# A change to a kernel

A Trainium2 kernel in Tile. Each change is traced through the code before it is run; then its result is given, and at the end why.

## The inputs

From the reference program:

~~~python
D_MODEL = 2048
BATCH = 1
SEQ = 256
DEPTH = 1
CHUNK = 64
Q_BLOCK = 128
ATT_HEADS = 4
ATT_HEAD_DIM = 128
ATT_V_DIM = 2 * ATT_HEAD_DIM
ATT_WIDTH = ATT_HEADS * ATT_V_DIM
ROPE_THETA = 10000.0
CONV_CH = D_MODEL - ATT_WIDTH
CONV_WIDTH = 31
QK_COLS = ATT_HEADS * 2 * ATT_HEAD_DIM
IN_COLS = 2 * QK_COLS + ATT_WIDTH + 2 * CONV_CH
MIX_WIDTH = ATT_WIDTH + CONV_CH
FFN_HIDDEN = int(math.ceil(8 * D_MODEL / 3 / 256) * 256)
EPS = 1e-6
LN_EPS = 1e-5
kernel_name = "hybrid_diffattn_conformerconv_block"
_drawn_inputs = setup_inputs
def setup_inputs(seed: int = 0) -> dict:
    key = jax.random.key(seed)
    ks = jax.random.split(key, 20)
    f32 = jnp.float32
    L = DEPTH
    d = ATT_HEAD_DIM
    nrm = lambda k, shape, s: jax.random.normal(k, shape, f32) * s
    return {
        "x": jax.random.normal(ks[0], (BATCH, SEQ, D_MODEL), f32),
        "norm1_g": 1.0 + nrm(ks[1], (L, D_MODEL), 0.02),
        "w_in": nrm(ks[2], (L, D_MODEL, IN_COLS), D_MODEL ** -0.5),
        "q_norm_g": 1.0 + nrm(ks[3], (L, d), 0.02),
        "k_norm_g": 1.0 + nrm(ks[4], (L, d), 0.02),
        "lambda_q1": nrm(ks[5], (L, d), 0.1),
        "lambda_k1": nrm(ks[6], (L, d), 0.1),
        "lambda_q2": nrm(ks[7], (L, d), 0.1),
        "lambda_k2": nrm(ks[8], (L, d), 0.1),
        "subln_g": 1.0 + nrm(ks[9], (L, ATT_V_DIM), 0.02),
        "conv_w": nrm(ks[10], (L, CONV_WIDTH, 1, CONV_CH), CONV_WIDTH ** -0.5),
        "conv_b": nrm(ks[11], (L, CONV_CH), 0.02),
        "conv_ln_g": 1.0 + nrm(ks[12], (L, CONV_CH), 0.02),
        "conv_ln_b": nrm(ks[13], (L, CONV_CH), 0.02),
        "w_out": nrm(ks[14], (L, MIX_WIDTH, D_MODEL), MIX_WIDTH ** -0.5),
        "norm2_g": 1.0 + nrm(ks[15], (L, D_MODEL), 0.02),
        "w_gate": nrm(ks[16], (L, D_MODEL, FFN_HIDDEN), D_MODEL ** -0.5),
        "w_up": nrm(ks[17], (L, D_MODEL, FFN_HIDDEN), D_MODEL ** -0.5),
        "w_down": nrm(ks[18], (L, FFN_HIDDEN, D_MODEL), FFN_HIDDEN ** -0.5),
    }
def setup_inputs(seed=0):
    import zlib
    import numpy as np
    out = dict(_drawn_inputs(seed))
    spreads = {}
    factors = {'norm1_g': 2.857,
     'q_norm_g': 5.88,
     'k_norm_g': 5.66,
     'lambda_k2': 3.823,
     'subln_g': 5.333,
     'conv_b': 3.369,
     'conv_ln_g': 6.362,
     'conv_ln_b': 7.004,
     'norm2_g': 4.373}
    for name, (base, spread) in spreads.items():
        noise = np.random.default_rng([zlib.crc32(name.encode()), seed]).standard_normal(out[name].shape)
        drawn = base * np.exp(spread * noise) if base else spread * noise
        out[name] = __import__('jax').numpy.asarray(drawn.astype(out[name].dtype))
    for name, factor in factors.items():
        out[name] = (out[name] * factor).astype(out[name].dtype)
    return out
~~~

## The kernel

This version passes the check below. Lines that stand in the diff are not repeated here, as marked.

~~~python
import math
from collections import deque
from contextlib import ExitStack
import numpy as np
import concourse.bass as bass
import concourse.tile as tile
from concourse import mybir
from concourse.masks import make_identity
from concourse._compat import with_exitstack
F32 = mybir.dt.float32
F32R = mybir.dt.float32r
AF = mybir.ActivationFunctionType
ALU = mybir.AluOpType
AX = mybir.AxisListType
P = 128
D = 2048
S = 256
NM = S // P
CHUNK = 64
H = 4
DH = 128
E = 2 * DH
CC = 1024
NCT = CC // P
W = 31
FF = 5632
KD = D // P
N = 512
EPS = 1e-6
LN_EPS = 1e-5
LAMBDA_INIT = 0.8 - 0.6 * math.exp(0.0)
# ... lines 32 to 40 stand in the diff
    ang = np.arange(S, dtype=np.float32)[:, None] * inv[None, :].astype(np.float32)
    c, s = np.cos(ang), np.sin(ang)
    return np.ascontiguousarray(
        np.stack([np.concatenate([c, c], -1), np.concatenate([-s, s], -1)], 1).astype(np.float32)
    )
@with_exitstack
def tile_block(
    ctx: ExitStack,
    tc: tile.TileContext,
    x, norm1_g, w_in, q_norm_g, k_norm_g, lambda_q1, lambda_k1, lambda_q2, lambda_k2,
    subln_g, conv_w, conv_b, conv_ln_g, conv_ln_b, w_out, norm2_g, w_gate, w_up, w_down,
    rope, out,
):
    nc = tc.nc
    PSUM = bass.MemoryType.PSUM
    act, dve, pool, pe, sp = nc.scalar, nc.vector, nc.gpsimd, nc.tensor, nc.sync
    const = ctx.enter_context(tc.tile_pool(name="const", bufs=1))
    lhs = ctx.enter_context(tc.tile_pool(name="lhs", bufs=KD))
    wp = ctx.enter_context(tc.tile_pool(name="wp", bufs=4))
    small = ctx.enter_context(tc.tile_pool(name="small", bufs=4))
    prestack = ExitStack()
    pre = prestack.enter_context(tc.tile_pool(name="pre", bufs=2))
# ... lines 63 to 71 stand in the diff
    pool.memset(neghalf, -0.5)
    NR = KD + KD + 2 + 3 * NCT
    rows = const.tile([NR, P], F32, tag="rows", name="rows")
    r0 = 0
    at = {}
    for key, src, n in (
        ("g1", norm1_g, KD), ("g2", norm2_g, KD), ("sg", subln_g, 2),
        ("cb", conv_b, NCT), ("lg", conv_ln_g, NCT), ("lb", conv_ln_b, NCT),
    ):
        act.dma_start(out=rows[r0 : r0 + n, :], in_=src.rearrange("o (k p) -> (o k) p", p=P))
        at[key] = r0
        r0 += n
    cols = const.tile([P, NR], F32, tag="cols", name="cols")
    ps = aux_ps.tile([P, N], F32, tag="aux", name="ps_cols")
    pe.transpose(ps[:, :NR], rows, ident[:NR, :NR])
    act.copy(cols, ps[:, :NR])
    def col(key, k):
        return cols[:, at[key] + k : at[key] + k + 1]
    cw = const.tile([P, NCT, W], F32, tag="cw", name="cw")
    gcs = {}
    neg_lam = const.tile([P, 1], F32, tag="neg_lam", name="neg_lam")
    def late_constants():
# ... lines 94 to 100 stand in the diff
            pool.dma_start(out=rt[m], in_=rope[m * P : (m + 1) * P])
        for i, g in enumerate((q_norm_g, k_norm_g)):
            pool.dma_start(out=gb[:, i, :], in_=g.partition_broadcast(P).rearrange("p o d -> p (o d)"))
        for i, v in enumerate((lambda_q1, lambda_k1, lambda_q2, lambda_k2)):
            pool.dma_start(out=lamv[:, i, :], in_=v.partition_broadcast(P).rearrange("p o d -> p (o d)"))
        pw = aux_ps.tile([P, N], F32, tag="aux", name="ps_cw")
        for ct in range(NCT):
            pe.transpose(pw[:, ct * W : (ct + 1) * W], cw_rows[ct * P // N][:, ct * P % N : ct * P % N + P], ident[:W, :W])
        act.copy(cw.rearrange("p c w -> p (c w)"), pw[:, : NCT * W])
        pool.tensor_scalar(cols[:, at["sg"] : at["sg"] + 2], cols[:, at["sg"] : at["sg"] + 2],
                           1.0 - LAMBDA_INIT, 0.0, ALU.mult, ALU.add)
        pool.tensor_scalar(gb[:, 0, :], gb[:, 0, :], 1.0 / math.sqrt(DH), 0.0, ALU.mult, ALU.add)
        for i, key in enumerate("qk"):
            for m in range(NM):
                t = const.tile([P, 2, DH], F32, tag=f"gcs{key}{m}", name=f"gcs{key}{m}")
                pool.tensor_tensor(t[:, 0, :], rt[m][:, 0, :], gb[:, i, :], ALU.mult)
                hd = DH // 2
                pool.tensor_tensor(t[:, 1, :hd], rt[m][:, 1, :hd], gb[:, i, hd:], ALU.mult)
                pool.tensor_tensor(t[:, 1, hd:], rt[m][:, 1, hd:], gb[:, i, :hd], ALU.mult)
                gcs[key, m] = t
        lp = pre.tile([P, 2, DH], F32, tag="wt", name="lp")
        for i in range(2):
            pool.tensor_tensor(lp[:, i, :], lamv[:, 2 * i, :], lamv[:, 2 * i + 1, :], ALU.mult)
        ls = const.tile([P, 2], F32, tag="ls", name="ls")
        dve.tensor_reduce(ls, lp, AX.X, ALU.add)
        le = const.tile([P, 2], F32, tag="le", name="le")
        act.activation(le, ls, AF.Exp)
        pool.tensor_tensor(neg_lam, le[:, 1:2], le[:, 0:1], ALU.subtract)
        pool.tensor_scalar(neg_lam, neg_lam, 1.0, -LAMBDA_INIT, ALU.mult, ALU.add)
    def rsqrt_mean(dst, ss, n, eps):
        k = dst.shape[-1]
        t = small.tile([P, 8], F32, tag="rsq", name="rsq")
        pool.tensor_scalar(t[:, :k], ss, 1.0 / n, eps, ALU.mult, ALU.add)
        pool.tensor_tensor(dst, t[:, :k], neghalf[:, :k], ALU.pow)
    def lhs_pair(pfx, k):
        hi = lhs.tile([P, S], F32R, tag="lhi", name=f"{pfx}hi{k}")
        lo = lhs.tile([P, S], F32R, tag="llo", name=f"{pfx}lo{k}")
        return hi, lo
    def split_scaled(pair, src, scale):
# ... lines 140 to 172 stand in the diff
        ks = list(ks)
        bkey = bkey if bkey is not None else ("b", len(chunks))
        for i in range(0, len(ks), NK):
            part = ks[i : i + NK]
# ... lines 177 to 260 stand in the diff
        if k == 0:
            dve.tensor_scalar(y[:, ct, :], src, wk, col("cb", ct), ALU.mult, ALU.add)
# ... lines 263 to 285 stand in the diff
            r = small.tile([P, 1], F32, tag="lnr", name="lnr")
            rsqrt_mean(r, mv[:, 1:2], 1.0, LN_EPS)
# ... lines 288 to 304 stand in the diff
                    lo = pre.tile([P, S], F32R, tag="mclo", name=f"mclo{ct}", bufs=NCT)
# ... lines 306 to 321 stand in the diff
                square_sum(ps[m][:, j * DH : (j + 1) * DH], ss[:, j : j + 1], scale=rstd1[m])
# ... lines 323 to 331 stand in the diff
            hd = DH // 2
            bc = lambda ap, n: ap.unsqueeze(1).to_broadcast([P, G, n])
            dve.tensor_tensor(t1, qn, bc(tab[:, 0, :], DH), ALU.mult)
# ... lines 335 to 348 stand in the diff
            for c in range(2):
# ... lines 350 to 372 stand in the diff
        pe.transpose(pt[:, 2, :], wts[1][:, P:], ident)
# ... lines 374 to 395 stand in the diff
                pe.transpose(pt[:, e, m * P : (m + 1) * P], atts[m][:, e * P : (e + 1) * P], ident)
        for e in range(2):
# ... lines 398 to 407 stand in the diff
    def out_done(n, ps):
# ... lines 409 to 414 stand in the diff
            for m in range(NM):
# ... lines 416 to 442 stand in the diff
                for m in range(NM):
                    c = (2 * t + i) * P
                    pe.transpose(pt[:, i, m * P : (m + 1) * P], aa[m][:, c : c + P], ident)
            hi = fp.tile([P, 2, S], F32R, tag="ahi", name="ahi", bufs=FGROUPS[0] * 2)
            lo = fp.tile([P, 2, S], F32R, tag="alo", name="alo", bufs=FGROUPS[0] * 2)
            act.copy(hi, pt)
# ... lines 449 to 483 stand in the diff
            block(w_gate, j * N, range(KD), fh, silu_done)
            block(w_up, j * N, range(KD), fh, lambda ps, j=j: up_done(j, ps))
# ... lines 486 to 498 stand in the diff
    "lambda_k2", "subln_g", "conv_w", "conv_b", "conv_ln_g", "conv_ln_b", "w_out", "norm2_g",
    "w_gate", "w_up", "w_down",
]
_FLAT = {"x": (S, D), "w_in": (D, 5120), "w_out": (D, D), "w_gate": (D, FF), "w_up": (D, FF), "w_down": (FF, D)}
def kernel(**inputs):
    import concourse.bacc as _bacc
    from concourse.bass_utils import run_bass_kernel_spmd as _run
    nc = _bacc.Bacc("TRN2", target_bir_lowering=False, num_devices=1)
    arrays, args = {}, []
    given = {name: np.asarray(inputs[name]) for name in _INS}
    given["rope"] = rope_constants()
    for name, a in given.items():
        a = np.ascontiguousarray(a.reshape(_FLAT.get(name, a.shape)))
# ... lines 512 to 518 stand in the diff
~~~

## The check

Each version is built for the chip and then run in the instruction-level simulator with its race detector on. The run must end, and the outputs must be finite and agree with the reference within bounds. A version can fail by a data race, a semaphore race, a deadlock, NaN or inf, wrong values, a read of memory that it has not written, or a refusal by the build. The simulator fills memory that was never written with NaN and refuses most reads of bytes that still belong to an earlier tile. Tile gives a tile its slot at its first write; tiles of one tag take their slots in the order in which the code first writes them, while other ready work may be reordered; a deadlock over slots is found when the kernel is built.

## Change 1, to the kernel above

~~~diff
--- before.py
+++ after.py
@@ -32,9 +32,13 @@
 THETA = 10000.0
 MASKED = -3.0e38
 NK = 2
+DEBUG = 1
 AHEAD = 3
-KTILE_US = 1.28
-TAP_US = 0.337
+RAW_BUFS = 5
+HL_BUFS = 4
+KTILE_US = 1.29
+TAP_US = 0.396
+LO_US = 0.568
 FGROUPS = (6, 5)
 def rope_constants():
     inv = np.float32(THETA) ** (-np.arange(0, DH, 2, dtype=np.float32) / np.float32(DH))
@@ -63,9 +67,6 @@
     acc_ps = ctx.enter_context(tc.tile_pool(name="acc", bufs=4, space=PSUM))
     aux_ps = ctx.enter_context(tc.tile_pool(name="aux", bufs=4, space=PSUM))
     h = [const.tile([P, D], F32, tag=f"h{m}", name=f"h{m}") for m in range(NM)]
-    def load_x(c):
-        for m in range(NM):
-            sp.dma_start(out=h[m][:, c * N : (c + 1) * N], in_=x[m * P : (m + 1) * P, c * N : (c + 1) * N])
     ident = const.tile([P, P], F32, tag="ident", name="ident")
     make_identity(nc, ident)
     neghalf = const.tile([P, 8], F32, tag="neghalf", name="neghalf")
@@ -94,7 +95,7 @@
         cw_rows = [pre.tile([W, N], F32, tag="va", name="cw_rows") for _ in range(CC // N)]
         for i in range(CC // N):
             pool.dma_start(out=cw_rows[i], in_=conv_w.rearrange("o w i c -> (o w i) c")[:, i * N : (i + 1) * N])
-        rt = [pre.tile([P, 2, DH], F32, tag="pr", name="rt") for _ in range(NM)]
+        rt = [pre.tile([P, 2, DH], F32, tag="pr", name="rt", bufs=4) for _ in range(NM)]
         gb = pre.tile([P, 2, DH], F32, tag="p1", name="gb")
         lamv = pre.tile([P, 4, DH], F32, tag="vb", name="lamv")
         for m in range(NM):
@@ -140,33 +141,23 @@
         hi, lo = pair
         act.activation(hi, src, AF.Copy, scale=scale)
         dve.scalar_tensor_tensor(lo, src, scale, hi.bitcast(F32), ALU.mult, ALU.subtract)
+    running = []
+    def start(gen):
+        running.append(gen)
+    def resume():
+        for g in list(running):
+            if next(g, StopIteration) is StopIteration:
+                running.remove(g)
     side = deque()
     credit = [0.0]
     def spend(us):
         credit[0] -= us
     def run_side():
-        credit[0] = min(credit[0] + NK * KTILE_US, NK * KTILE_US)
+        credit[0] = min(credit[0] + KTILE_US, KTILE_US)
         while side and credit[0] > 0:
             us, fn = side.popleft()
             spend(us)
             fn()
-    def drain_side():
-        print('left', len(side))
-        while side:
-            side.popleft()[1]()
-    def split_chunk(w, k0, nk, c0):
-        raw = wp.tile([P, NK, N], F32, tag="raw", name="raw", bufs=5)
-        parts = [(c0, N)] if isinstance(c0, int) else c0
-        o = 0
-        for c, n in parts:
-            sp.dma_start(out=raw[:, :nk, o : o + n],
-                         in_=w[k0 * P : (k0 + nk) * P, c : c + n].rearrange("(k p) n -> p k n", p=P))
-            o += n
-        hi = wp.tile([P, NK, N], F32R, tag="whi", name="whi")
-        lo = wp.tile([P, NK, N], F32R, tag="wlo", name="wlo")
-        act.copy(hi[:, :nk, :], raw[:, :nk, :])
-        dve.tensor_tensor(lo[:, :nk, :], raw[:, :nk, :], hi[:, :nk, :].bitcast(F32), ALU.subtract)
-        return hi, lo
     chunks = []
     before = {}
     def block(w, c0, ks, xs, done=None, bkey=None, first=True, last=True):
@@ -177,84 +168,118 @@
             end = i + NK >= len(ks)
             chunks.append(dict(w=w, k0=part[0], nk=len(part), c0=c0, xs=xs, bkey=bkey,
                                first=first and i == 0, last=last and end, done=done if end else None))
+    def split_chunk(w, k0, nk, c0, **_):
+        raw = wp.tile([P, NK, N], F32, tag="raw", name="raw", bufs=RAW_BUFS)
+        parts = [(c0, N)] if isinstance(c0, int) else c0
+        o = 0
+        for c, n in parts:
+            sp.dma_start(out=raw[:, :nk, o : o + n],
+                         in_=w[k0 * P : (k0 + nk) * P, c : c + n].rearrange("(k p) n -> p k n", p=P))
+            o += n
+        hi = wp.tile([P, NK, N], F32R, tag="whi", name="whi", bufs=HL_BUFS)
+        lo = wp.tile([P, NK, N], F32R, tag="wlo", name="wlo", bufs=HL_BUFS)
+        act.copy(hi[:, :nk, :], raw[:, :nk, :])
+        dve.tensor_tensor(lo[:, :nk, :], raw[:, :nk, :], hi[:, :nk, :].bitcast(F32), ALU.subtract)
+        spend(LO_US * nk)
+        return hi, lo
+    def operand(xs, k):
+        while (pair := xs(k)) is None:
+            if DEBUG: print("late", k, len(side))
+            while side:
+                side.popleft()[1]()
+            resume()
+        return pair
     accs = {}
+    def multiply(c, hi, lo):
+        key = c["bkey"]
+        if c["first"]:
+            accs[key] = [acc_ps.tile([P, N], F32, tag="acc", name="acc") for _ in range(NM)]
+        ps = accs[key]
+        for j in range(c["nk"]):
+            xhi, xlo = operand(c["xs"], c["k0"] + j)
+            st = c["first"] and j == 0
+            en = c["last"] and j == c["nk"] - 1
+            for m in range(NM):
+                ms = slice(m * P, (m + 1) * P)
+                pe.matmul(ps[m], xhi[:, ms], hi[:, j, :], start=st, stop=False)
+                pe.matmul(ps[m], xhi[:, ms], lo[:, j, :], start=False, stop=False)
+                pe.matmul(ps[m], xlo[:, ms], hi[:, j, :], start=False, stop=en)
+            resume()
+            run_side()
+        if c["done"]:
+            start(c["done"](ps))
     def run_chunks():
         ready = deque()
         n = len(chunks)
-        for i in range(n + AHEAD):
-            if i in before:
-                before[i]()
-            if i < n:
-                c = chunks[i]
-                ready.append(split_chunk(c["w"], c["k0"], c["nk"], c["c0"]))
-            if i < AHEAD:
-                continue
-            c = chunks[i - AHEAD]
-            hi, lo = ready.popleft()
-            key = c["bkey"]
-            if c["first"]:
-                accs[key] = [acc_ps.tile([P, N], F32, tag="acc", name="acc") for _ in range(NM)]
-            ps = accs[key]
-            for j in range(c["nk"]):
-                xhi, xlo = c["xs"](c["k0"] + j)
-                for m in range(NM):
-                    ms = slice(m * P, (m + 1) * P)
-                    st = c["first"] and j == 0
-                    en = c["last"] and j == c["nk"] - 1
-                    pe.matmul(ps[m], xhi[:, ms], hi[:, j, :], start=st, stop=False)
-                    pe.matmul(ps[m], xhi[:, ms], lo[:, j, :], start=False, stop=False)
-                    pe.matmul(ps[m], xlo[:, ms], hi[:, j, :], start=False, stop=en)
-            if c["done"]:
-                c["done"](ps)
-            spend(NK * 0.6)
-            run_side()
+        i = 0
+        for t in range(n):
+            while i < min(n, t + 1 + lead(t)):
+                if i in before:
+                    before[i]()
+                ready.append(split_chunk(**chunks[i]))
+                i += 1
+            multiply(chunks[t], *ready.popleft())
+        while running:
+            resume()
     xT = {}
     rstd1 = [const.tile([P, 1], F32, tag=f"rstd1_{m}", name=f"rstd1_{m}") for m in range(NM)]
-    ss1 = [small.tile([P, D // N], F32, tag=f"ss1_{m}", name=f"ss1_{m}", bufs=1) for m in range(NM)]
+    ss1 = [small.tile([P, KD // NK], F32, tag=f"ss1_{m}", name=f"ss1_{m}", bufs=1) for m in range(NM)]
     def square_sum(src, accum, **kw):
         junk = pre.tile([P, N], F32, tag="junk", name="junk", bufs=1)
         act.activation(junk[:, : src.shape[-1]], src, AF.Square, accum_out=accum, **kw)
+    def x_load(c):
+        cs = slice(c * NK * P, (c + 1) * NK * P)
+        for m in range(NM):
+            sp.dma_start(out=h[m][:, cs], in_=x[m * P : (m + 1) * P, cs])
     def x_chunk(c):
-        load_x(c)
-        for k in range(c * N // P, (c + 1) * N // P):
+        for k in range(c * NK, (c + 1) * NK):
             ps = aux_ps.tile([P, N], F32, tag="aux", name="ps_x")
             for m in range(NM):
                 pe.transpose(ps[:, m * P : (m + 1) * P], h[m][:, k * P : (k + 1) * P], ident)
             xT[k] = lhs_pair("x", k)
             split_scaled(xT[k], ps[:, :S], col("g1", k))
-        for m in range(NM):
-            square_sum(h[m][:, c * N : (c + 1) * N], ss1[m][:, c : c + 1])
-    def x_norm():
+    def x_squares():
+        for c in range(KD // NK):
+            for m in range(NM):
+                square_sum(h[m][:, c * NK * P : (c + 1) * NK * P], ss1[m][:, c : c + 1])
+            if c % 2:
+                yield
         for m in range(NM):
             ss = small.tile([P, 1], F32, tag="ss1", name="ss1")
             dve.tensor_reduce(ss, ss1[m], AX.X, ALU.add)
             rsqrt_mean(rstd1[m], ss, D, EPS)
     NB = N // P
+    HN = N // 2
     upad = [pre.tile([P, NB, S + W - 1], F32, tag=f"upad{b}", name=f"upad{b}", bufs=1) for b in range(CC // N)]
     for b in range(CC // N):
         pool.memset(upad[b][:, :, : W - 1], 0.0)
     y = pre.tile([P, NCT, S], F32, tag="y", name="y", bufs=1)
-    HN = N // 2
     def glu_done(b, ps):
+        yield
+        sig = []
+        for m in range(NM):
+            sig.append(pre.tile([P, HN], F32, tag="p1", name="sig"))
+            act.activation(sig[m], ps[m][:, :HN], AF.Sigmoid, scale=rstd1[m])
+        yield
         us = []
         for m in range(NM):
-            sig = pre.tile([P, HN], F32, tag="sig", name="sig")
-            act.activation(sig, ps[m][:, :HN], AF.Sigmoid, scale=rstd1[m])
-            u = pre.tile([P, HN], F32, tag="u", name="u")
-            dve.scalar_tensor_tensor(u, ps[m][:, HN:], rstd1[m], sig, ALU.mult, ALU.mult)
+            u = pre.tile([P, HN], F32, tag="wt", name="u")
+            dve.scalar_tensor_tensor(u, ps[m][:, HN:], rstd1[m], sig[m], ALU.mult, ALU.mult)
             us.append(u)
+        spend(0.7)
+        yield
         pt = aux_ps.tile([P, 2, S], F32, tag="aux", name="ps_u")
         for j in range(2):
             for m in range(NM):
                 pe.transpose(pt[:, j, m * P : (m + 1) * P], us[m][:, j * P : (j + 1) * P], ident)
         c0 = 2 * b
         act.copy(upad[c0 // NB][:, c0 % NB : c0 % NB + 2, W - 1 :], pt)
-        spend(0.7)
+        yield
         for k in range(W):
             for ct in (c0, c0 + 1):
                 side.append((TAP_US, lambda k=k, ct=ct: tap(k, ct)))
         if b % 2:
-            side.append((1.2, lambda: conv_back(b // 2)))
+            side.append((0.0, lambda: start(conv_back(b // 2))))
     def tap(k, ct):
         src = upad[ct // NB][:, ct % NB, k : k + S]
         wk = cw[:, ct, k : k + 1]
@@ -263,23 +288,27 @@
         else:
             dve.scalar_tensor_tensor(y[:, ct, :], src, wk, y[:, ct, :], ALU.mult, ALU.add)
     ytok = {}
-    stats = {}
-    def conv_back(b):
-        for m in range(NM):
-            pt = aux_ps.tile([P, N], F32, tag="aux", name="ps_y")
-            for i in range(N // P):
-                pe.transpose(pt[:, i * P : (i + 1) * P], y[:, b * (N // P) + i, m * P : (m + 1) * P], ident)
-            if m not in stats:
-                stats[m] = pre.tile([P, 2, dve.BN_STATS_DIM], F32, tag=f"stats{m}", name=f"stats{m}", bufs=1)
-            dve.bn_stats(stats[m][:, b, :], pt)
-            yt = upad[b].rearrange("p c s -> p (c s)")[:, m * N : (m + 1) * N]
-            act.copy(yt, pt)
-            ytok[m, b] = yt
-        if b == 1:
-            layer_norm()
+    stats = [small.tile([P, 2, dve.BN_STATS_DIM], F32, tag=f"stats{m}", name=f"stats{m}", bufs=1) for m in range(NM)]
     mixc = {}
     mixa = {}
-    def layer_norm():
+    def conv_back(b):
+        pts = []
+        for m in range(NM):
+            pt = aux_ps.tile([P, N], F32, tag="aux", name="ps_y")
+            for i in range(NB):
+                pe.transpose(pt[:, i * P : (i + 1) * P], y[:, b * NB + i, m * P : (m + 1) * P], ident)
+            pts.append(pt)
+        yield
+        for m in range(NM):
+            dve.bn_stats(stats[m][:, b, :], pts[m])
+            yt = upad[b].rearrange("p c s -> p (c s)")[:, m * N : (m + 1) * N]
+            act.copy(yt, pts[m])
+            ytok[m, b] = yt
+        spend(1.2)
+        if b == 0:
+            return
+        yield
+        lnr, lnb = [], []
         for m in range(NM):
             mv = small.tile([P, 2], F32, tag="mv", name="mv")
             dve.bn_aggr(mv, stats[m].rearrange("p a b -> p (a b)"))
@@ -288,17 +317,23 @@
             nmr = small.tile([P, 1], F32, tag="lnb", name="lnb")
             pool.tensor_tensor(nmr, mv[:, 0:1], r, ALU.mult)
             pool.tensor_scalar(nmr, nmr, -1.0, 0.0, ALU.mult, ALU.add)
-            for b in range(2):
-                act.activation(ytok[m, b], ytok[m, b], AF.Identity, bias=nmr, scale=r)
+            lnr.append(r)
+            lnb.append(nmr)
+        yield
+        yield
         for b in range(2):
-            for t in range(N // P // 2):
+            for m in range(NM):
+                act.activation(ytok[m, b], ytok[m, b], AF.Identity, bias=lnb[m], scale=lnr[m])
+            yield
+        for b in range(2):
+            for t in range(NB // 2):
                 pt = aux_ps.tile([P, 2, S], F32, tag="aux", name="ps_ln")
                 for j in range(2):
                     i = 2 * t + j
                     for m in range(NM):
                         pe.transpose(pt[:, j, m * P : (m + 1) * P], ytok[m, b][:, i * P : (i + 1) * P], ident)
                 for j in range(2):
-                    ct = b * (N // P) + 2 * t + j
+                    ct = b * NB + 2 * t + j
                     z = pre.tile([P, S], F32, tag="z", name="z")
                     act.activation(z, pt[:, j, :], AF.Silu, bias=col("lb", ct), scale=col("lg", ct))
                     hi = pre.tile([P, S], F32R, tag="mchi", name=f"mchi{ct}", bufs=NCT)
@@ -306,16 +341,14 @@
                     act.copy(hi, z)
                     dve.tensor_tensor(lo, z, hi.bitcast(F32), ALU.subtract)
                     mixc[ct] = (hi, lo)
+                spend(0.7)
+                yield
     v_sb = [pre.tile([P, H * E], F32, tag=f"v{m}", name=f"v{m}", bufs=1) for m in range(NM)]
     qkT = {key: pre.tile([P, 2 * H, S], F32, tag=f"{key}T", name=f"{key}T", bufs=1) for key in "qk"}
-    def v_done(b, ps):
-        for m in range(NM):
-            act.activation(v_sb[m][:, b * N : (b + 1) * N], ps[m], AF.Copy, scale=rstd1[m])
-        attend_values(2 * b)
-        attend_values(2 * b + 1)
     def qk_done(key, b, ps):
-        spend(4.2)
         G = N // DH
+        yield
+        fs = []
         for m in range(NM):
             ss = small.tile([P, G], F32, tag="ssq", name="ssq")
             for j in range(G):
@@ -323,9 +356,14 @@
             f = small.tile([P, G], F32, tag="fq", name="fq")
             rsqrt_mean(f, ss, DH, EPS)
             pool.tensor_scalar(f, f, rstd1[m], 0.0, ALU.mult, ALU.add)
+            fs.append(f)
+            yield
+        yield
+        for m in range(NM):
             qn = pre.tile([P, G, DH], F32, tag="va", name="qn")
             for j in range(G):
-                act.activation(qn[:, j, :], ps[m][:, j * DH : (j + 1) * DH], AF.Copy, scale=f[:, j : j + 1])
+                act.activation(qn[:, j, :], ps[m][:, j * DH : (j + 1) * DH], AF.Copy, scale=fs[m][:, j : j + 1])
+            yield
             t1 = pre.tile([P, G, DH], F32, tag="vb", name="t1")
             t2 = pre.tile([P, G, DH], F32, tag="vc", name="t2")
             tab = gcs[key, m]
@@ -335,14 +373,21 @@
             dve.tensor_tensor(t2[:, :, :hd], qn[:, :, hd:], bc(tab[:, 1, :hd], hd), ALU.mult)
             dve.tensor_tensor(t2[:, :, hd:], qn[:, :, :hd], bc(tab[:, 1, hd:], hd), ALU.mult)
             dve.tensor_tensor(t1, t1, t2, ALU.add)
+            spend(2.1)
+            yield
             pt = aux_ps.tile([P, G, P], F32, tag="aux", name="ps_qk")
             for j in range(G):
                 pe.transpose(pt[:, j, :], t1[:, j, :], ident)
             act.copy(qkT[key][:, b * G : (b + 1) * G, m * P : (m + 1) * P], pt)
+        if key == "q":
+            yield
+            for hd in (2 * b, 2 * b + 1):
+                start(attend_scores(hd))
+                yield
+                yield
     wTs = {}
     def attend_scores(hd):
-        spend(2.6)
-        wts = []
+        scs = []
         for m in range(NM):
             L = (m + 1) * P
             sc = aux_ps.tile([P, 2, S], F32, tag="aux", name="ps_s")
@@ -350,23 +395,50 @@
                 g = 2 * hd + c
                 pe.matmul(sc[:, c, :L], qkT["q"][:, g, m * P : (m + 1) * P], qkT["k"][:, g, :L],
                           start=True, stop=True)
+            scs.append(sc)
+        yield
+        prs, sms = [], []
+        for m in range(NM):
+            L = (m + 1) * P
+            sc = scs[m]
             dve.memset(sc[:CHUNK, :, L - CHUNK : L], MASKED)
             nmx = small.tile([P, 2], F32, tag="nmx", name="nmx")
             dve.tensor_reduce(nmx, sc[:, :, :L], AX.X, ALU.max, negate=True)
-            pr = pre.tile([P, 2, S], F32, tag="pr", name="pr")
+            pr = pre.tile([P, 2, S], F32, tag="pr", name="pr", bufs=4)
             sm = small.tile([P, 2], F32, tag="sm", name="sm")
             for c in range(2):
                 act.activation(pr[:, c, :L], sc[:, c, :L], AF.Exp, bias=nmx[:, c : c + 1],
                                accum_out=sm[:, c : c + 1])
+            prs.append(pr)
+            sms.append(sm)
+        spend(1.4)
+        yield
+        yield
+        rs, a1s = [], []
+        for m in range(NM):
             r = small.tile([P, 2], F32, tag="r", name="r")
-            dve.reciprocal(r, sm)
+            dve.reciprocal(r, sms[m])
             a1 = small.tile([P, 1], F32, tag="a1", name="a1")
             pool.tensor_tensor(a1, r[:, 1:2], neg_lam, ALU.mult)
+            rs.append(r)
+            a1s.append(a1)
+        spend(0.3)
+        yield
+        p1s = []
+        for m in range(NM):
+            L = (m + 1) * P
             p1 = pre.tile([P, S], F32, tag="p1", name="p1")
-            act.activation(p1[:, :L], pr[:, 1, :L], AF.Copy, scale=a1)
+            act.activation(p1[:, :L], prs[m][:, 1, :L], AF.Copy, scale=a1s[m])
+            p1s.append(p1)
+        yield
+        wts = []
+        for m in range(NM):
+            L = (m + 1) * P
             wt = pre.tile([P, S], F32, tag="wt", name="wt")
-            dve.scalar_tensor_tensor(wt[:, :L], pr[:, 0, :L], r[:, 0:1], p1[:, :L], ALU.mult, ALU.add)
+            dve.scalar_tensor_tensor(wt[:, :L], prs[m][:, 0, :L], rs[m][:, 0:1], p1s[m][:, :L], ALU.mult, ALU.add)
             wts.append(wt)
+        spend(0.7)
+        yield
         pt = aux_ps.tile([P, 3, P], F32, tag="aux", name="ps_wt")
         pe.transpose(pt[:, 0, :], wts[0][:, :P], ident)
         pe.transpose(pt[:, 1, :], wts[1][:, :P], ident)
@@ -374,22 +446,39 @@
         wT = pre.tile([P, 3, P], F32, tag="wT", name="wT")
         act.copy(wT, pt)
         wTs[hd] = wT
+    def v_done(b, ps):
+        yield
+        for m in range(NM):
+            act.activation(v_sb[m][:, b * N : (b + 1) * N], ps[m], AF.Copy, scale=rstd1[m])
+        yield
+        for hd in (2 * b, 2 * b + 1):
+            start(attend_values(hd))
+            yield
     def attend_values(hd):
-        spend(0.7)
+        while hd not in wTs:
+            yield
         wT = wTs.pop(hd)
-        atts = []
+        os_, rs, atts = [], [], []
         for m in range(NM):
             o = aux_ps.tile([P, N], F32, tag="aux", name="ps_o")
             for k in range(m + 1):
                 pe.matmul(o[:, :E], wT[:, (0 if m == 0 else 1 + k), :], v_sb[k][:, hd * E : (hd + 1) * E],
                           start=k == 0, stop=k == m)
+            os_.append(o)
+        yield
+        for m in range(NM):
             ss = small.tile([P, 1], F32, tag="sso", name="sso")
-            square_sum(o[:, :E], ss)
+            square_sum(os_[m][:, :E], ss)
             r = small.tile([P, 1], F32, tag="ro", name="ro")
             rsqrt_mean(r, ss, E, EPS)
+            rs.append(r)
+        yield
+        yield
+        for m in range(NM):
             at_ = pre.tile([P, E], F32, tag="att", name="att")
-            act.activation(at_, o[:, :E], AF.Copy, scale=r)
+            act.activation(at_, os_[m][:, :E], AF.Copy, scale=rs[m])
             atts.append(at_)
+        yield
         pt = aux_ps.tile([P, 2, S], F32, tag="aux", name="ps_at")
         for e in range(2):
             for m in range(NM):
@@ -398,10 +487,7 @@
             mixa[2 * hd + e] = lhs_pair("a", 2 * hd + e) if hd >= 2 else tuple(
                 pre.tile([P, S], F32R, tag=t, name=t, bufs=4) for t in ("mahi", "malo"))
             split_scaled(mixa[2 * hd + e], pt[:, e, :], col("sg", e))
-    def q_done(b, ps):
-        qk_done("q", b, ps)
-        attend_scores(2 * b)
-        attend_scores(2 * b + 1)
+        spend(0.7)
     hT = {}
     ss2 = [const.tile([P, 4], F32, tag=f"ss2_{m}", name=f"ss2_{m}") for m in range(NM)]
     rstd2 = [const.tile([P, 1], F32, tag=f"rstd2_{m}", name=f"rstd2_{m}") for m in range(NM)]
@@ -409,6 +495,7 @@
         cs = slice(n * N, (n + 1) * N)
         for m in range(NM):
             dve.tensor_tensor(h[m][:, cs], h[m][:, cs], ps[m], ALU.add)
+        yield
         for t in range(N // P):
             k = n * (N // P) + t
             pt = aux_ps.tile([P, N], F32, tag="aux", name="ps_h")
@@ -416,27 +503,37 @@
                 pe.transpose(pt[:, m * P : (m + 1) * P], h[m][:, k * P : (k + 1) * P], ident)
             hT[k] = lhs_pair("h", k)
             split_scaled(hT[k], pt[:, :S], col("g2", k))
+            if t % 2:
+                yield
         for m in range(NM):
             square_sum(h[m][:, cs], ss2[m][:, n : n + 1])
         if n == D // N - 1:
+            yield
             for m in range(NM):
                 ss = small.tile([P, 1], F32, tag="ssh", name="ssh")
                 dve.tensor_reduce(ss, ss2[m], AX.X, ALU.add)
                 rsqrt_mean(rstd2[m], ss, D, EPS)
+            yield
+            yield
+            prestack.close()
+            ffn["pool"] = ctx.enter_context(tc.tile_pool(name="ffn", bufs=1))
     ffn = {}
     actT = {}
     sil = {}
     def silu_done(ps):
+        yield
         for m in range(NM):
             sil[m] = ffn["pool"].tile([P, N], F32, tag="sil", name="sil", bufs=4)
             act.activation(sil[m], ps[m], AF.Silu, scale=rstd2[m])
     def up_done(j, ps):
         fp = ffn["pool"]
+        yield
         aa = []
         for m in range(NM):
             a = fp.tile([P, N], F32, tag="a", name="a", bufs=4)
             dve.scalar_tensor_tensor(a, ps[m], rstd2[m], sil[m], ALU.mult, ALU.mult)
             aa.append(a)
+        yield
         for t in range(N // P // 2):
             pt = aux_ps.tile([P, 2, S], F32, tag="aux", name="ps_a")
             for i in range(2):
@@ -449,35 +546,29 @@
             dve.tensor_tensor(lo, pt, hi.bitcast(F32), ALU.subtract)
             for i in range(2):
                 actT[j * (N // P) + 2 * t + i] = (hi[:, i, :], lo[:, i, :])
+            yield
     def down_done(g, n, ps):
         cs = slice(n * N, (n + 1) * N)
         for m in range(NM):
             dve.tensor_tensor(h[m][:, cs], h[m][:, cs], ps[m], ALU.add)
             if g == len(FGROUPS) - 1:
                 sp.dma_start(out=out[m * P : (m + 1) * P, cs], in_=h[m][:, cs])
+        yield
     QC, KC, VC, AC, GC = 0, 1024, 2048, 3072, 4096
-    fx = lambda k: xT[k]
-    fm = lambda k: mixa[k] if k < 8 else mixc[k - 8]
-    fh = lambda k: hT[k]
-    fa = lambda k: actT[k]
+    fx, fh, fa = xT.get, hT.get, actT.get
+    fm = lambda k: mixa.get(k) if k < 8 else mixc.get(k - 8)
     for b in range(CC // HN):
         block(w_in, [(GC + b * HN, HN), (AC + b * HN, HN)], range(KD), fx, lambda ps, b=b: glu_done(b, ps))
     for b in range(2):
         block(w_in, KC + b * N, range(KD), fx, lambda ps, b=b: qk_done("k", b, ps))
-        block(w_in, QC + b * N, range(KD), fx, lambda ps, b=b: q_done(b, ps))
+        block(w_in, QC + b * N, range(KD), fx, lambda ps, b=b: qk_done("q", b, ps))
         block(w_in, VC + b * N, range(KD), fx, lambda ps, b=b: v_done(b, ps))
     for ks, first, last in ((range(0, 4), True, False), (range(4, 8), False, False), (range(8, 16), False, True)):
         for n in range(2):
             block(w_out, n * N, ks, fm, (lambda ps, n=n: out_done(n, ps)) if last else None,
                   bkey=("o", n), first=first, last=last)
-        if not last:
-            n_conv = len(chunks)
     for n in range(2, 4):
         block(w_out, n * N, range(16), fm, lambda ps, n=n: out_done(n, ps))
-    def to_ffn():
-        prestack.close()
-        ffn["pool"] = ctx.enter_context(tc.tile_pool(name="ffn", bufs=1))
-    n_ffn = len(chunks)
     j0 = 0
     for g, nb in enumerate(FGROUPS):
         for j in range(j0, j0 + nb):
@@ -486,13 +577,18 @@
         for n in range(D // N):
             block(w_down, n * N, range(j0 * 4, (j0 + nb) * 4), fa, lambda ps, g=g, n=n: down_done(g, n, ps))
         j0 += nb
-    per = N // P // NK
-    for c in range(D // N):
-        before[c * per] = lambda c=c: x_chunk(c)
-    before[D // N * per - 1] = x_norm
-    before[D // N * per] = late_constants
-    before[n_ffn + AHEAD] = to_ffn
-    before[n_conv + AHEAD] = drain_side
+    XC = KD // NK
+    lead = lambda t: 1 if t < XC else AHEAD
+    def x_first(c):
+        if c == 0:
+            x_load(0)
+        if c + 1 < XC:
+            x_load(c + 1)
+        x_chunk(c)
+    for c in range(XC):
+        before[c] = lambda c=c: x_first(c)
+    before[2] = lambda: (x_first(2), start(x_squares()))
+    before[XC] = late_constants
     run_chunks()
 _INS = [
     "x", "norm1_g", "w_in", "q_norm_g", "k_norm_g", "lambda_q1", "lambda_k1", "lambda_q2",
@@ -512,7 +608,7 @@
         arrays[f"in_{name}_dram"] = a
         args.append(nc.dram_tensor(f"in_{name}_dram", a.shape, mybir.dt.from_np(a.dtype), kind="ExternalInput").ap())
     args.append(nc.dram_tensor("out_0_dram", (S, D), F32, kind="ExternalOutput").ap())
-    with tile.TileContext(nc, schedule_with_timeline_sim=True) as tc:
+    with tile.TileContext(nc) as tc, tc.manual_schedule():
         tile_block(tc, *args)
     r = _run(nc, [arrays], core_ids=[0])
     return np.asarray(r.results[0]["out_0_dram"]).reshape(1, S, D)
~~~

### Trace

1. Hunks, in the diff's order.
 - Constants: DEBUG, RAW_BUFS=5, HL_BUFS=4, new timing numbers.
 - `load_x` is removed. `rt` gets bufs=4 in tag `pr`.
 - `start`/`resume` add generators. `run_side` credit is now per k-tile. `drain_side` is removed.
 - `split_chunk` moves below `block`; `operand` and `multiply` are new; `run_chunks` uses `lead(t)`.
 - `ss1` becomes [P, 8]. `x_load`, `x_chunk` and `x_squares` work on 256-column chunks of `h`.
 - `glu_done` moves to tags `p1` and `wt`. `conv_back` absorbs `layer_norm`.
 - `qk_done`, `attend_scores`, `v_done`, `attend_values`, `out_done`, `silu_done`, `up_done` and `down_done` become generators.
 - `to_ffn` moves into `out_done`. Operand lookups become `.get`. The `before` hooks are rewritten. The context becomes `tc.manual_schedule()`.

2. Names and generator mechanics. `lead` is bound in `tile_block` before `run_chunks()` is called, so the closure finds it. `next(g, StopIteration) is StopIteration` returns the default once a generator ends, and the generator is then removed. Every `done` callee contains a `yield`, so `start(c["done"](ps))` always receives a generator. `split_chunk(**chunks[i])` passes xs, bkey, first, last and done, and `**_` takes them. No Python error here.

3. `resume()` walks `list(running)`, a snapshot. A generator started inside a resume first runs at the next one. `multiply` calls `resume()` once per j, so twice per chunk (NK=2). These counts are what the later timing rests on.

4. `run_chunks` with `lead = 1` for t < 8: the loop is `while i < min(n, t + 2)`.
 - t=0: i=0 runs `before[0]`, that is x_load(0), x_load(1), x_chunk(0). i=1 runs x_load(2), x_chunk(1).
 - t=1: i=2 runs `before[2]`, that is x_load(3), x_chunk(2), then `start(x_squares())`.
 - t=2: i=3 runs x_load(4), x_chunk(3).
 - t=3: i=4 runs x_load(5). t=4 runs x_load(6). t=5 runs x_load(7).
 The x_chunk transposes read chunk c, loaded one hook earlier, and multiply t reads `xT[2t]` and `xT[2t+1]`, built by the hook of chunk t. Those reads are covered, and `operand` never sees None here.

5. Does `x_squares` keep behind the loads? Its loop squares `h[m][:, c*256 : (c+1)*256]` for c in 0..7 and yields at odd c, so one resume covers two chunks.
 - t=1, j=0: c=0 and 1. Both loaded.
 - t=1, j=1: c=2 and 3. Chunk 3 was loaded by `before[2]`, so covered.
 - t=2, j=0: c=4 and 5. Chunk 4 was loaded by `before[3]`. Chunk 5 (columns 1280 to 1535) is loaded only by `before[4]`, at t=3.
 - t=2, j=1: c=6 and 7. Their loads come at t=4 and t=5.
 - t=3, j=0: `dve.tensor_reduce(ss, ss1[m], ...)` and `rsqrt_mean(rstd1[m], ...)`.
 So six ACT Square instructions (c=5, 6, 7, for two m) precede in program order the DMAs that first write those bytes.

6. Could something else have written those columns, or could the dependency be taken the other way? `h` is a const tile; its printed writers are `x_load` and, much later, `out_done`/`down_done`. The old `load_x` is removed. Dependencies follow traced order, so the later DMA waits on the earlier Square as a write-after-read; the Square does not wait for the DMA. `manual_schedule` cannot rescue this, since a read traced before the write takes the earlier contents. Could `operand` have delayed the generator? It calls `resume()` only on None, which would advance it further. The reads therefore hit columns 1280 to 2047 of `h` unwritten on every run.

7. Consequence: the simulator fills that memory with NaN, so `ss1[m][:, 5:8]` are NaN, then `rstd1[m]` is NaN through the reduce. `rstd1` scales `sig`, `u`, v and f, so the outputs would be NaN as well, unless the read itself is stopped first.

8. Slots of the moved tags. `sig` and the attention p1 use `p1` with the pool default of 2; each generator allocates two and reads them one resume later. In `glu_done`, `us` goes into `wt` (2) and is read by the transposes at the next resume. `late_constants` runs at t=7 and finishes using `gb`, `lamv`, `lp` and `rt` inside the call, before `glu_done` starts at the end of chunk 7. Two `attend_scores` start two resumes apart, so their p1 and wt windows do not overlap. These close.

9. aux PSUM, four slots. `attend_values` for two heads starts one resume apart. The first allocates two `ps_o` at resume 4 after `v_done` starts and frees them at 7; the second allocates at 5 and frees at 8. So four slots are held at resumes 5 and 6. An aux request from `conv_back` landing there would wait on ACT work traced later. The waiting instruction is on PE, while the release comes from `act.activation(at_, ...)`. Whether the builder objects to that order is not settled by the printed lines, and whether `conv_back` lands there depends on the credit arithmetic. A possible deadlock, not a shown one.

10. lhs pairs: 16 slots. `mixa` 4..7 take the slots of xT 0..3 after the last v block has read them. hT 0..11 take xT 4..15, and hT 12..15 are made after the n=3 block has read `mixa`. Closed by the order of `block` calls.

11. Pool switch: `out_done(3)` reaches `prestack.close()` at its eighth resume, while the first `silu_done` starts only after the 16 resumes of the gate block. `ffn["pool"]` exists in time.

12. Operands: `bn_stats` and the `act.copy` read `pts` in PSUM, legal for VectorE and ScalarE. The Pool operations touch only SBUF tiles, in line with the Trainium skill's PSUM page, which bars GpSimd from PSUM.

13. Weighing: the early Squares of step 5 are certain on every schedule and occur within the first three chunks. The aux pressure of step 9 is only possible. The forecast is a read of never-written `h` columns, with NaN in `rstd1` as the symptom if the read is reported by its value instead.

Verdict before the run: it reads memory that it has not written, or goes out of bounds (chance of passing: 3 in 100).

### Result

The version read memory that it had not written, or went out of bounds.

~~~text
RuntimeError: Attempt to read data for sbuf tensor h0_78 (id: 6) accessed memory that's uninitialized
~~~

## Trying a fix

Step 5 found it: `h0_78` is the tile `h[0]`, whose chunks 5 to 7 `x_squares` reads before `x_load` writes them. The `before[2]` hook starts the generator too early. A repair must start it after `x_load(7)`, which `x_first(6)` issues, and still finish `rstd1` before `glu_done` reads it.

~~~diff
--- before.py
+++ after.py
@@ -588,5 +588,5 @@
     for c in range(XC):
         before[c] = lambda c=c: x_first(c)
-    before[2] = lambda: (x_first(2), start(x_squares()))
+    before[XC - 2] = lambda: (x_first(XC - 2), start(x_squares()))
     before[XC] = late_constants
     run_chunks()
~~~

`before[6]` runs at t=5 and issues the last load before the generator starts. The squares take the four resumes of t=5 and t=6, and the reduction comes at t=7, j=0. `glu_done` first reads `rstd1` at t=8, j=1. No slot count, tile or credit changes. The remaining risk is a later fault that the early stop hid; the build itself had already got through, so the aux pressure of step 9 weighs little. Chance of passing: 88 in 100.

The patched version passed the check.

The pass confirms that starting `x_squares` from `before[6]`, which issues `x_load(7)` first, cures the fault; the patched version was not run on a chip. All eight loads now precede the first Square in program order. That gives up placing the early squares among the hooks that still issue loads, since even chunk 0 waits until t=5. The sentence before the diff that a repair "must" start the generator after `x_load(7)` is too strict: by the printed code a start from `before[5]`, at t=4, would also do, since the squares of chunks 4 to 7 would then come at t=5, after `before[6]` has issued that load. That start was not run.

## Why change 1 failed

Tile orders a read and a write of the same bytes as the code traces them, so a load must be traced before its reader. Before the change, `x_chunk` called `load_x(c)` at its head and took the squares at its end, which protected them.

On a chip (not run) the squares would take stale SBUF bytes and `rstd1` would be wrong; nothing makes ACT wait for data whose DMA is issued later.

The trace in hindsight. Step 5 decided it, and its columns and six early Squares hold when recounted.

Step 11 is false in "at its eighth resume": `out_done` has six yields when n is 3 (after the adds, two in the transposes, one after the squares, two after the reduce), so `prestack.close()` comes at the seventh. Its conclusion stands against 16 resumes. Step 4's "loaded one hook earlier" does not hold for chunk 0, which `before[0]` loads itself; its transposes still follow that load.

Step 9's doubt, left open as unknown builder behaviour, concerns lines the patched version also has; that version passed the build and the simulator, so no deadlock arises there.

To carry over. When work is moved from straight-line code into a resumable generator, tabulate its progress per resume against the hook that issues each load, and check that every chunk's load is issued before its first read.
